# A change to a kernel

A Trainium2 kernel in Tile. Each change is traced through the code before it is run; then its result is given, and at the end why.

## The inputs

From the reference program:

~~~python
D_MODEL = 1024
BATCH = 1
SEQ = 512
DEPTH = 1
N_MEM = 256
D_FF = 2816
NORM_EPS = 1e-6
NEG_INF = -1e30
FORCE_SCORE = 1e4
NSA_HEADS = 8
NSA_GROUPS = 2
NSA_HPG = NSA_HEADS // NSA_GROUPS
NSA_HEAD_DIM = 64
CMP_BLOCK = 32
CMP_STRIDE = 16
CMP_HIDDEN = 256
SEL_BLOCK = 64
SEL_TOPK = 16
WINDOW = 512
WIN_QBLOCK = 128
SEL_QCHUNK = 16
REL_BUCKETS = 32
REL_MAX_DIST = 128
DN_HEADS = 4
DN_HEAD_DIM = 128
DN_CONV = 4
DN_CHUNK = 64
X_HEADS = 4
X_HEAD_DIM = 128
N_BRANCH = 3
NSA_Q = NSA_HEADS * NSA_HEAD_DIM
NSA_KV = NSA_GROUPS * NSA_HEAD_DIM
DN_W = DN_HEADS * DN_HEAD_DIM
X_W = X_HEADS * X_HEAD_DIM
IN_SPLITS = (NSA_Q, 6 * NSA_KV, 3 * NSA_HEADS, 3 * DN_W, DN_HEADS, DN_HEADS, DN_W, X_W)
IN_WIDTH = NSA_Q + 6 * NSA_KV + 3 * NSA_HEADS + 3 * DN_W + 2 * DN_HEADS + DN_W + X_W
kernel_name = "hybrid_nsa_deltanet_memory_macaron_block"
~~~

The reference program's inputs, by name, type and shape:

~~~text
x: float32 [1, 512, 1024]
mem: float32 [1, 256, 1024]
ffn1_pre_norm: float32 [1, 1024]
ffn1_w_gate: float32 [1, 1024, 2816]
ffn1_w_up: float32 [1, 1024, 2816]
ffn1_w_down: float32 [1, 2816, 1024]
ffn1_post_norm: float32 [1, 1024]
mix_pre_norm: float32 [1, 1024]
w_in: float32 [1, 1024, 3872]
cmp_pos_k: float32 [1, 32, 64]
cmp_pos_v: float32 [1, 32, 64]
cmp_k_w1: float32 [1, 2048, 256]
cmp_k_w2: float32 [1, 256, 64]
cmp_v_w1: float32 [1, 2048, 256]
cmp_v_w2: float32 [1, 256, 64]
rel_bias: float32 [32, 8]
dn_conv_w: float32 [1, 4, 1536]
dn_a_log: float32 [1, 4]
dn_dt_bias: float32 [1, 4]
dn_out_norm: float32 [1, 128]
mem_norm: float32 [1, 1024]
w_mem_kv: float32 [1, 1024, 1024]
w_branch_nsa: float32 [1, 512, 1024]
w_branch_dn: float32 [1, 512, 1024]
w_branch_mem: float32 [1, 512, 1024]
w_branch_gate: float32 [1, 1024, 3072]
w_out: float32 [1, 1024, 1024]
mix_post_norm: float32 [1, 1024]
ffn2_pre_norm: float32 [1, 1024]
ffn2_w_gate: float32 [1, 1024, 2816]
ffn2_w_up: float32 [1, 1024, 2816]
ffn2_w_down: float32 [1, 2816, 1024]
ffn2_post_norm: float32 [1, 1024]
~~~

## The kernel

This version passes the check below. Parts that the changes do not touch are left out, as marked.

~~~python
import contextlib
import math
import numpy as np
import concourse.bass as bass
import concourse.tile as tile
from concourse import mybir
from concourse._compat import with_exitstack
F32 = mybir.dt.float32
F32R = mybir.dt.float32r
BF16 = mybir.dt.bfloat16
I32 = mybir.dt.int32
AF = mybir.ActivationFunctionType
OP = mybir.AluOpType
AX = mybir.AxisListType
P = 128
D = 1024
KT = 8
TB = 4
SEQ = 512
NMEM = 256
DFF = 2816
FT = DFF // P
NH = 8
# ... lines 24 to 30 left out
PRM = {'order': ['i', 'a', 'w', 'c01', 'h01', 'c00', 'c10', 'c02', 'r0', 'h00', 'h02', 'c12', 'k0', 'h10', 'c22', 'l0', 'c11', 'h11', 'h12', 'r1', 'z', 'k1', 'c21', 'l1', 'h22', 'b0', 'c20', 'h21', 'e0', 'r2', 'h20', 'c32', 'd00', 'l2', 'c31', 'h31', 'k2', 'r3', 'c30', 'd01', 'l3', 'b1', 'd02', 'x0', 's00', 'e1', 'd10', 'h32', 'x1', 'd11', 'h30', 's01', 's02', 's03', 'q0', 'p0', 'o0', 'k3', 'p1', 'q3', 'p2', 'p3', 'd12', 's10', 'p4', 'q1', 'p5', 's11', 'p6', 'p7', 's12', 'q2', 'f', 's13', 'o1'], 'dma': {'l': 'sync', 'b': 'sync', 'd': 'scalar', 'c': 'sync', 'r': 'sync'}, 'off': {'h31': 400, 'h00': 20, 'r1': 50, 'h32': 50, 'h11': 200, 'h12': 200, 'd10': 100, 'A01': 100, 'A10': 100, 'A11': 100, 'A20': 100, 'A31': 100, 'A21': 200, 'x0': 20, 'x1': 20, 'C2': 50, 'L': 200, 'S310': 400, 'S001': 20, 'S311': 400, 'A30': 100, 'r0': 400, 'd02': 20, 's11': 50, 'V20': 400, 'l3': 100, 'q1': 20, 'f': 400, 'l1': 20, 'h20': 100, 'h22': 100, 'r3': 50, 'P010': 100, 'y': 100, 'h02': 50, 'S101': 20, 'A00': 100, 'Q0': 50, 'Q1': 50, 'Q2': 50, 'Q3': 50, 'P110': 400, 'V31': 50, 'd01': 200, 'o0': 400, 'p0': 50, 'p1': 50, 'p2': 50, 'p4': 50, 'p5': 50, 'p6': 50, 'p7': 50, 'b1': 20, 'h01': 100, 'M15': 20, 'P201': 400, 'e0': 100, 'e1': 100, 'o1': 20, 'q0': 50, 'q2': 20, 'h21': 20, 'd11': 50, 'p3': 50}, 'ph': 'e', 'po': 'ss', 'xpd': (0, 1, 2), 'order2': ['K1', 'K0', 'B', 'M10', 'C3', 'Q0', 'C0', 'Q1', 'S000', 'S001', 'P001', 'C1', 'P000', 'S010', 'C2', 'S011', 'V00', 'P010', 'S100', 'P011', 'S110', 'Q2', 'V01', 'P100', 'S101', 'W0', 'P101', 'S111', 'Q3', 'M12', 'V10', 'P110', 'S200', 'P111', 'S210', 'V11', 'P200', 'M14', 'S201', 'M15', 'P201', 'S211', 'W1', 'V20', 'P210', 'M11', 'P211', 'V21', 'S301', 'S300', 'W2', 'P301', 'S311', 'P300', 'L', 'M13', 'S310', 'G0', 'V30', 'P310', 'G2', 'M16', 'P311', 'V31', 'W3', 'A00', 'M00', 'M17', 'A01', 'G1', 'U0', 'A10', 'M05', 'A11', 'G3', 'A30', 'A31', 'U1', 'U3', 'M03', 'A20', 'A21', 'U2', 'M07', 'M22', 'M02', 'M20', 'M24', 'M06', 'M27', 'M21', 'M01', 'M26', 'M23', 'M04', 'M25'], 'order0': ['d0', 'p0', 'n0', 't0', 'd1', 'k2', 'k0', 'p2', 'p3', 'k1', 'n1', 'v', 'k3', 't1'], 'order3': ['s2', 's3', 's7', 's6', 's1', 's5', 's0', 's4', 'd01', 'd00', 'g', 'p0', 'd10', 'n0', 't0', 'd11', 'p1', 'n1', 't1'], 't3': (('mm', 'r'), ('e', 's')), 'pool': {'W2': 2, 's13': 3, 'k0': 0, 'k1': 0, 'k2': 0, 'k3': 2, 'p3': 1, 'C0': 0, 'C1': 0, 'C2': 0, 'C3': 2, 'S310': 0, 'L': 3, 'd11': 3, 'p0': 1, 'p1': 1, 'p2': 1, 'p4': 2, 'p5': 1, 'p6': 1, 'p7': 1, 'S311': 0, 'h01': 0, 'h00': 0, 'h02': 0, 'h10': 0, 'h11': 0, 'h12': 0, 'h22': 0, 'h21': 0, 'h20': 0, 'h31': 0, 'h30': 3, 'h32': 0, 'i': 2, 'P011': 2, 'c21': 0, 'd01': 2, 'S000': 0, 'S001': 0, 'S010': 0, 'S011': 0, 'S100': 0, 'S101': 0, 'S110': 0, 'S111': 0, 'S200': 0, 'S201': 0, 'S210': 0, 'S211': 0, 'S300': 0, 'S301': 0, 'M24': 2, 'G2': 2, 'A01': 0, 'M10': 2, 'M15': 2, 'M12': 2, 'M14': 2, 'M13': 2, 'M17': 2, 'M11': 2, 'M16': 2, 'M23': 0, 'M27': 3, 'M01': 2, 'M00': 2, 'M03': 0, 'M07': 2, 'M06': 0, 'M22': 2, 'M04': 2, 'M20': 2, 'M26': 3, 'M02': 0, 'M21': 2, 'M25': 2, 'M05': 2, 'c11': 1, 'o1': 3, 'P000': 2, 'P001': 1, 'P010': 2, 'P100': 2, 'P101': 2, 'P110': 2, 'P111': 2, 'P200': 2, 'P201': 2, 'P210': 2, 'P211': 2, 'P301': 0, 'P300': 2, 'P310': 2, 'P311': 2, 'c12': 0, 'b1': 1, 'x0': 0, 'x1': 0, 'V21': 0, 'c30': 0, 'c01': 0, 'c02': 0, 'c00': 0, 'c10': 0, 'c22': 0, 'c20': 0, 'c31': 0, 'c32': 0, 's01': 3, 'A31': 0, 'd12': 0, 'y': 2, 'G0': 2, 'G1': 2, 'G3': 2, 'U3': 0, 'W3': 2, 'r1': 2, 's12': 3, 'U2': 0, 'Q0': 2, 'Q1': 2, 'Q2': 2, 'Q3': 1, 's00': 3, 's02': 2, 's03': 3, 's10': 3, 's11': 3, 'e1': 2, 'd00': 1, 'U0': 0, 'U1': 0, 'l2': 0}, 'pool3': {'d00': 3, 'd01': 3, 'd10': 3, 'd11': 3, 'p1': 2, 't1': 3, 't0': 3, 's5': 2, 's7': 2, 's1': 2, 's0': 2, 's3': 2, 's6': 2, 's2': 2, 's4': 2, 'q0': 1}, 'pool0': {}, 'off0': {'p3': 20, 'n1': 50, 't1': 100}, 'off3': {'s1': 20, 's5': 200, 'g': 200, 't0': 400}, 'tt': ('e', 's'), 'order_s': ['t00', 'w10', 'w00', 't01', 't02', 'w01', 't03', 'w11', 'R0', 'F000', 'x', 't13', 'F101', 't10', 't11', 'F200', 't12', 'R1', 'c', 'F110', 'F211', 'F011'], 't0': ('e', 's'), 'rs': ((0, 1), (0, 0)), 'ra': (1, 1), 'warm': 8, 'pools': {'F000': 0, 'F101': 2, 'F200': 2, 'F011': 2, 'F110': 2, 'F211': 2, 'w10': 0, 'w11': 0, 't00': 0, 't01': 0, 't02': 0, 't03': 0, 't13': 0, 't10': 0, 't11': 0, 't12': 0, 'w00': 0, 'w01': 0}, 'ptc': 'vvs', 'cva': 'v', 'offs': {'t13': 100, 'R1': 400}, 'vnc': 's', 'sp3': 0, 'hsc': 'vv', 'sf2': 4, 'psc': 'vvvv', 'sp1': 0, 'vbs': 'v', 't1c': 'vs'}
class Body:
    def __init__(self, ctx, tc, a, out, tap):
        self.tc, self.nc, self.a, self.out, self.tap = tc, tc.nc, a, out, tap
        pool = lambda name, **k: ctx.enter_context(tc.tile_pool(name=name, **k))
        self.sp = pool("sp", bufs=2)
        self.cp = pool("cp", bufs=1)
        self.ring, self.ringi = None, 0
        self.nload, self.pool_every = 0, 0
        self.tp = pool("tp", bufs=2)
        self.wp = pool("wp", bufs=1)
        self.wx, self.nx = None, 0
# ... lines 43 to 45 left out
        wm = self.tp.tile([P, 512], BF16, tag="tmpb", bufs=2, name="wm")
# ... lines 47 to 50 left out
        pw = self.bank("o", "warm")
        for _ in range(PRM.get("warm", 10)):
            nc.tensor.matmul(pw, wm[:, :P], wm, start=True, stop=True)
        self.cst = self.cp.tile([P, C_END], F32, name="cst")
        nc.sync.dma_start(self.cst[:, :P], a["consts"][:, :P])
        x = self.load_x(a["x"], tbs=(0, 1))
        self.ident = self.cst[:, C_ID : C_ID + P]
        self.gpre = self.sp.tile([P, 4, KT], F32, name="gpre", bufs=1)
        self.msk = self.sp.tile([P, 9], F32, name="msk", bufs=1)
        nc.sync.dma_start(self.gpre, a["gains_pre"])
        self.x0 = x
        self.dmaq = 0
    def bank(self, tag, name):
        return self.ps.tile([P, 512], F32, tag=tag, bufs=self.BANKS[tag], name=name)
# ... lines 65 to 70 stand in the diff
    WB, WX = (4, 3, 3), (2, 2, 1)
    def wload(self, src, n=512, lo=None):
        nc = self.nc
        wp, (r, h, l) = self.wp, self.WB
        self.nx += 1
        if self.wx is not None and self.nx % 3 == 0:
            wp, (r, h, l) = self.wx, self.WX
        ring = self.ring if self.ring and self.ringi >= 0 else (None, None)
        new = lambda i, tag, dt, bufs: wp.tile([P, n], dt, tag=tag, name=tag, bufs=bufs) if ring[i] is None else ring[i][:, self.ringi % KT]
        raw, hi = new(0, "wraw", F32, r), new(1, "whi", F32R, h)
        if lo is None:
            lo = wp.tile([P, n], F32R, tag="wlo", name="wlo", bufs=l)
        self.ringi += 1
        nc.sync.dma_start(raw, src)
        nc.scalar.copy(hi, raw)
        self.nload += 1
        eng = nc.gpsimd if self.pool_every and self.nload % self.pool_every == 0 else nc.vector
        eng.tensor_tensor(lo, raw, hi.bitcast(F32), op=OP.subtract)
        return hi, lo
# ... lines 90 to 96 left out
    def split(self, hi, lo, src):
        self.nc.scalar.copy(hi, src)
        self.nc.vector.tensor_tensor(lo, src, hi.bitcast(F32), op=OP.subtract)
    def rsqrt(self, ss, n, scale, eps, name):
# ... lines 101 to 103 left out
        v.tensor_scalar(m, ss, float(scale), float(eps), op0=OP.mult, op1=OP.add)
# ... lines 105 to 114 left out
    def norm(self, xs, tbs, spread=False):
# ... lines 116 to 119 left out
            jk = self.tp.tile([P, D], BF16, tag="tmpa", bufs=2, name="junk")
# ... lines 121 to 128 left out
    def transp(self, xs, which, hi, lo, tbs, tags=("e",), ks=range(KT)):
# ... lines 130 to 140 left out
    def normT(self, xs, which, hi, lo, tbs, tags=("e",)):
        self.norm(xs, tbs)
        self.transp(xs, which, hi, lo, tbs, tags)
    def copy(self, eng, out, src):
        (self.nc.scalar.copy if eng == "s" else self.nc.vector.tensor_copy)(out, src)
    def scale(self, eng, out, src, r):
# ... lines 147 to 150 left out
    def rowscale(self, xs, tbs, RB, engs, tag, after=None):
# ... lines 152 to 155 left out
            jk = self.tp.tile([P, D], BF16, tag="tmpa", bufs=2, name="junk")
# ... lines 157 to 163 left out
        dg = self.tp.tile([P, n + 1, P], F32, tag="tmpb", bufs=2, name="dg")
# ... lines 165 to 173 left out
    def pn_tiles(self):
        return [self.cp.tile([P, 4, 512], F32, tag=t, name=t + "pn") for t in ("mth", "mtl")]
    def post_gain(self, gname, f, pool):
        gb = pool.tile([P, 2, 512], F32, tag="gb", name="gb", bufs=1)
        self.nc.sync.dma_start(gb.rearrange("p h d -> p (h d)"), self.a[gname].partition_broadcast(P))
        if f != 1.0:
            self.nc.vector.tensor_scalar(gb, gb, float(f), None, op0=OP.mult)
        return gb
    def postnorm(self, acc, x, gb, sc, tbs, store, tmp, pre=None, s2=None, last=False, spread=False, early=False):
        nc = self.nc
        n = len(tbs)
        pre = pre or {}
        if s2 is None:
            s2 = self.sp.tile([P, 2, n], F32, tag="s2", name="s2")
            self.sumsq(acc[0], s2, 0, n)
        else:
            s2 = s2[:, :, tbs[0] % s2.shape[2] :][:, :, :n]
        def gain(h):
            for i in range(n):
                if (h, i) not in pre:
                    t = pre[h, i] = tmp()
                    nc.vector.tensor_tensor(t, acc[h][i], gb[:, h], op=OP.mult)
        if last or early:
            gain(0)
        self.sumsq(acc[1], s2, 1, n)
# ... lines 199 to 201 left out
        nc.vector.tensor_tensor(ss, s2[:, 0], s2[:, 1], op=OP.add)
        if last:
            gain(1)
        r = self.rsqrt(ss, n, sc * sc / D, EPS, "rp")
# ... lines 206 to 209 left out
        for i, b in enumerate(tbs):
            for h in range(2):
                c = slice(h * 512, h * 512 + 512)
                if spread:
                    nc.scalar.activation(pre[h, i], pre[h, i], AF.Copy, scale=r[:, i : i + 1])
                    nc.gpsimd.tensor_tensor(x[b][:, c], x[b][:, c], pre[h, i], op=OP.add)
                else:
                    nc.vector.scalar_tensor_tensor(x[b][:, c], pre[h, i], r[:, i : i + 1], x[b][:, c], op0=OP.mult, op1=OP.add)
                if last:
# ... lines 219 to 246 stand in the diff
        n = 4 * len(ws)
        for k in range(n):
            wh, wl = ws[k // 4]
# ... lines 250 to 267 stand in the diff
            for k in range(kts - lag, kts):
                mm(i, k)
    def load_x(self, src, x=None, after=None, tbs=range(TB)):
        if x is None:
            ts = [self.tp.tile([P, 2, D], F32, tag=t, name=t, bufs=1) for t in ("xa", "xb")]
            x = [ts[b // 2][:, b % 2] for b in range(TB)]
        for b in tbs:
            i = self.nc.sync.dma_start(x[b], src[b * P : (b + 1) * P])
            if after is not None:
                self.order(i, after)
        return x
# ... lines 279 to 281 left out
    def xt(self):
        return (self.cp.tile([P, KT, SEQ], F32R, tag="xth", name="xth"),
                self.cp.tile([P, KT, SEQ], F32R, tag="xtl", name="xtl"))
    def mem_norm(self):
        mh = self.cp.tile([P, KT, NMEM], F32R, tag="mth", name="mth")
        ml = self.cp.tile([P, KT, NMEM], F32R, tag="mtl", name="mtl")
        xm = self.tp.tile([P, 2, D], F32, tag="xa", name="xm", bufs=1)
        self.nc.sync.dma_start(xm, self.a["mem"].rearrange("(b p) d -> p b d", p=P))
        self.normT([xm[:, 0], xm[:, 1]], 2, mh, ml, (0, 1))
        return mh, ml
    def mem_k(self, h, mh, ml, d):
        p = self.prod_fm(self.wload2(self.a["mem_k"][h]), mh, ml, slice(0, NMEM))
        self.mem_out(p, d[0][:, h * NMEM : (h + 1) * NMEM])
    def mem_out(self, p, d):
        t = self.tp.tile([P, 512], F32, tag="tmpb", name="mkv", bufs=2)[:, : p.shape[1]]
        self.nc.scalar.copy(t, p)
        self.nc.sync.dma_start(d, t)
    def mem_v(self, mh, ml, d):
        pv = [self.mm("pmv0"), self.mm("pmv1")]
        for k in range(KT):
            wh, wl = self.wload(self.a["mem_v"][0, k])
            for b in range(2):
                t = slice(b * P, b * P + P)
                self.mm3(pv[b], mh[:, k, t], ml[:, k, t], wh, wl, k == 0, k == KT - 1)
        for b in range(2):
            self.mem_out(pv[b], d[1][:, b * 512 : (b + 1) * 512])
    def tm_prod(self, wname, n, uh, ul):
        ps = [self.bank(t, "ptm") for t in ("mm", "mm", "o", "r")]
        for k in range(KT):
            wh, wl = self.wload(self.a[wname][k], n)
# ... lines 312 to 329 left out
    def dn_scalars(self, sm, mp):
# ... lines 331 to 334 left out
        sg = mp.tile([P, TB, 28], F32, name="sg28")
# ... lines 336 to 339 left out
        xa, na, mx, e, z, z2, pl = (t(s) for s in ("xa", "na", "mx", "spe", "spz", "spz2", "spp"))
# ... lines 341 to 357 left out
        gb = mp.tile([P, 32], F32, name="gbt")
        pg = self.bank("e", "pgc")
# ... lines 360 to 385 left out
    T4 = [P, TB, P]
# ... lines 387 to 389 left out
    def dn_head(self, h, s, y, sc, dp, d):
        nc, v, te = self.nc, self.nc.vector, self.nc.tensor
        beta = sc[2]
        T4, psb = self.T4, self.psb
# ... lines 394 to 417 left out
        T = (dp if s else self.da).tile(T4, F32, tag="qkT"[s::2], name="qkT"[s::2], bufs=4 if s else 1)
# ... lines 419 to 423 left out
    def dn_rows(self, h, sc, d):
        nc, g = self.nc, self.nc.gpsimd
        sg, gc, beta, nbg, dr = sc
# ... lines 427 to 435 left out
    def dn_lt(self, h, d, dp):
        nc, v, g, te = self.nc, self.nc.vector, self.nc.gpsimd, self.nc.tensor
# ... lines 438 to 461 left out
    def dn_subst(self, h, dp):
# ... lines 463 to 468 left out
        B = self.da.tile([NB, 2, 16, 16], F32, tag="Bi", name="Bi", bufs=1)
# ... lines 470 to 483 left out
    def dn_double(self, h, st, Dc, dp):
        nc, v, g, te = self.nc, self.nc.vector, self.nc.gpsimd, self.nc.tensor
        T4, psb = self.T4, self.psb
# ... lines 487 to 495 left out
    def dn_level(self, h, k, st, dp):
        nc, v, te = self.nc, self.nc.vector, self.nc.tensor
        T4, psb = self.T4, self.psb
# ... lines 499 to 504 left out
        for i in range(2):
            p = psb("s", "pt1")[:, :, :64]
            T1.append(dp.tile(T4, F32, tag="T1", name="T1", bufs=2))
# ... lines 508 to 531 left out
    def dn_states(self, h, n, st, nbg, dp, R):
        nc, v, te = self.nc, self.nc.vector, self.nc.tensor
# ... lines 534 to 536 left out
        ps, po, S = R["p"], R["o"], R["S"]
# ... lines 538 to 542 left out
        for i in range(2):
            te.matmul(ps[i][:, 1], st[h + i]["DT"][:, n], st[h + i]["vb"][:, n], start=True, stop=True)
            vns.append(dp.tile([P, P], F32, tag="vn", name="vn", bufs=4))
            (nc.scalar.copy if PRM.get("vnc", "s") == "s" else v.tensor_copy)(vns[i], ps[i][:, 1])
        S2 = [None, None]
        for i in range(2) if n < 3 else ():
            te.matmul(ps[i][:, 2], st[h + i]["kd"][:, n], vns[i], start=True, stop=True)
            S2[i] = dp.tile([P, P], F32, tag="S", name="S", bufs=4)
            if n:
                v.scalar_tensor_tensor(S2[i], S[i], st[h + i]["gl"][:, n : n + 1], ps[i][:, 2], op0=OP.mult, op1=OP.add)
            else:
                v.tensor_copy(S2[i], ps[i][:, 2])
        for i in range(2):
            if n:
                te.matmul(po[i][:, n], st[h + i]["qdT"][:, n], S[i], start=True, stop=False)
            te.matmul(po[i][:, n], st[h + i]["QK"][:, n], vns[i], start=not n, stop=True)
        R["S"] = S2
    def dn_out(self, h, po, zg, oh, ol, dp):
        nc, v, te = self.nc, self.nc.vector, self.nc.tensor
# ... lines 562 to 566 left out
        r = self.rsqrt(ss.rearrange("p i n -> p (i n)"), 2 * TB, 1.0 / P, EPS, "dor")
        for i in range(2):
            on = dp.tile(self.T4, F32, tag="on", name="on", bufs=2)
            pt = self.psb(("r", "o")[i], "pot")
            for n in range(TB):
                v.scalar_tensor_tensor(on[:, n], po[i][:, n], r[:, i * TB + n : i * TB + n + 1], zg[:, n, h + i], op0=OP.mult, op1=OP.mult)
                te.transpose(pt[:, n], on[:, n], self.ident)
            pt = pt.rearrange("p n d -> p (n d)")
# ... lines 575 to 586 stand in the diff
        n = self.RR // 16
        def part(i):
# ... lines 589 to 599 stand in the diff
            else:
                nc.sync.dma_start(dc[:, c], rp[::16])
        return dt, dc, part
    def tbl(self, dt, h, pool):
        t = pool.tile([P, SEQ], F32, tag="tbl", name="tbl", bufs=3)
        f = dt[h].rearrange("p x -> (p x)")
        n = self.RR
        for o in range(0, P, n):
            self.nc.sync.dma_start(t[o : o + n], bass.AP(tensor=f.tensor, offset=f.offset + 127 - o, ap=[[RL - 1, n], [1, SEQ]]))
        return t
    def cmp_bias(self, dc, src, op_):
        CB = op_.tile([P, TB, 4, 2, 32], F32, name="CB")
        for a in range(8):
            o = dc.offset + 7 - a
            self.nc.sync.dma_start(src[16 * a : 16 * a + 16], bass.AP(tensor=dc.tensor, offset=o, ap=[[NJ, 16], [16 * NJ, NH], [1, 56]]))
# ... lines 615 to 617 left out
    def cmp_in(self, which, uh, ul, cm):
# ... lines 619 to 621 left out
        X = cm.tile([P, 16, 2, 32], F32, name=f"X{which}")
        nc.gpsimd.memset(X, 0.0)
        p = self.prod_fm(self.wload2(self.a["w_cmp"][which]), uh, ul)
        for par in range(2):
            q = slice(64 * par, 64 * par + 64)
            for g in range(2):
                ev = p[64 * g : 64 * g + 64].rearrange("p (c m r) -> p m c r", m=8, r=2)
                for hf in range(2):
                    nc.vector.tensor_tensor(X[q, 8 * hf : 8 * hf + 8, g, :31], ev[:, :, hf : hf + 31, par],
                                            pos[q, 8 * hf : 8 * hf + 8, None].to_broadcast([64, 8, 31]), op=OP.add)
# ... lines 632 to 725 left out
    def nsa_soft(self, i, g, br, A, K, tb, sg, ap_):
        nc, v, te = self.nc, self.nc.vector, self.nc.tensor
# ... lines 728 to 746 left out
    def nsa_pt(self, Pm, ap_):
        nc, v, te = self.nc, self.nc.vector, self.nc.tensor
        PT = ap_.tile([P, 1280], F32, tag="PT", name="PT", bufs=2)
        for bank, kbs in enumerate(((0,), (1, 3), (2,))):
# ... lines 751 to 756 left out
            dst = PT[:, bank * 512 : bank * 512 + o]
            (nc.scalar.copy if PRM.get("ptc", "svs")[bank] == "s" else v.tensor_copy)(dst, pt[:, :o])
        return PT
    def nsa_pv(self, i, br, po, pts, vt):
        te = self.nc.tensor
# ... lines 762 to 767 left out
    def mem_soft(self, h, pr, mq, kT, PT, ap_):
        nc, v, te = self.nc, self.nc.vector, self.nc.tensor
# ... lines 770 to 784 left out
        pt = self.bank("s", "pmt")
        for kb in range(2):
            for q in range(2):
                te.transpose(pt[:, (2 * kb + q) * P : (2 * kb + q + 1) * P], Pm[:, q, kb * P : kb * P + P], self.ident)
        nc.scalar.copy(PT[:, :, pr * 256 : pr * 256 + 256], pt.rearrange("p (k q) -> p k q", k=2))
    def mem_pv(self, h, PT, vt, oh, ol):
        p = self.bank("r", "pmo")
        for kb in range(2):
            self.nc.tensor.matmul(p, vt[:, kb, h * P : h * P + P], PT[:, kb], start=kb == 0, stop=kb == 1)
        self.split(oh[:, h], ol[:, h], p)
    def merge_tile(self, br, j, uh, ul, oh, ol, mg, first):
        nc, v = self.nc, self.nc.vector
        pg = self.prod_fm(self.wload2(self.a["w_gate"][br * 8 + j]), uh, ul)
        t = self.tp.tile([P, SEQ], F32, tag="tmpa", bufs=2, name="tg")
        nc.scalar.activation(t, pg, AF.Tanh, scale=0.5)
        pp = self.prod_fm([self.wload(self.a["w_br"][br, j])], oh, ol)
        if first:
            return v.scalar_tensor_tensor(mg[:, j], t, 1.0, pp, op0=OP.add, op1=OP.mult)
        t2 = self.tp.tile([P, SEQ], F32, tag="tmpb", bufs=2, name="tg2")
        v.scalar_tensor_tensor(t2, t, 1.0, pp, op0=OP.add, op1=OP.mult)
        return nc.gpsimd.tensor_tensor(mg[:, j], mg[:, j], t2, op=OP.add)
    def tasks(self, task, order, pool0="", key=""):
        for t in order:
            off = PRM.get("off" + key, {}).get(t, 0)
            self.pool_every = PRM.get("pool" + key, {}).get(t, 2 if pool0 and t[0] not in pool0 else 0)
            with contextlib.ExitStack() as x:
                if off:
                    x.enter_context(self.tc.high_priority(offset=off))
                task[t[0]](*map(int, t[1:]))
    def run(self):
# ... lines 815 to 831 stand in the diff
            task = {
                "t": feat,
                "w": lambda i, c: pre[i].append(self.wload(a["ffn1_" + "gu"[i]][0][:, c * 512 : c * 512 + 512])),
                "x": lambda: self.load_x(a["x"], x, tbs=(2, 3)),
                "c": consts,
# ... lines 837 to 874 stand in the diff
        self.wx = None
        with tc.tile_pool(name="mx", bufs=1) as mp:
            big = self.tp.tile([P, 2 * D], F32, tag="xb", name="big", bufs=1)
            zg = self.tp.tile([P, TB, 4, P], F32, tag="xa", name="zg", bufs=1)
            odh = self.cp.tile([P, 4, SEQ], F32R, tag="mth", name="odh")
            odl = self.cp.tile([P, 4, SEQ], F32R, tag="mtl", name="odl")
            vt = big[:, :1024].rearrange("p (b c) -> p b c", b=TB)
            qT = [mp.tile([P, SEQ], F32, name=f"qT{i}") for i in range(4)]
            self.cw = mp.tile([P, 12, 4], F32, name="cw")
            self.dnog = mp.tile([P, 1], F32, name="dnog")
            def proj(dst, w, scale=1.0):
                p = self.prod_fm(self.wload2(w), uh, ul)
                nc.scalar.activation(dst, p, AF.Copy, scale=scale)
            with tc.tile_pool(name="cm", bufs=1) as cmp_, tc.tile_pool(name="da", bufs=1) as self.da, tc.tile_pool(name="dn", bufs=1) as dp:
                st, ys, Xs, R, E, sc = [{} for _ in range(4)], {}, {}, [{}, {}], {}, []
# ... lines 890 to 893 left out
                task = {
                    "i": lambda: E.update(sm=self.in_vs(uh, ul, mp, vt)),
                    "w": small,
                    "a": lambda: sc.extend(self.dn_scalars(E["sm"], mp)),
                    "z": lambda: self.in_z(uh, ul, zg),
                    "c": conv,
                    "h": lambda h, s: self.dn_head(h, s, ys[h, s], sc, dp, st[h]),
                    "r": lambda h: self.dn_rows(h, sc, st[h]),
                    "l": lambda h: self.dn_lt(h, st[h], dp),
                    "k": lambda h: self.dn_qk(h, st[h], dp),
                    "b": lambda i: R[i].update(Dc=self.dn_subst(2 * i, dp)),
                    "e": lambda i: self.dn_double(2 * i, st, R[i]["Dc"], dp),
                    "d": lambda i, k: self.dn_level(2 * i, k, st, dp),
# ... lines 907 to 915 left out
                sg = sc[0]
                self.tap("odh", odh)
            with tc.tile_pool(name="at", bufs=1) as ap_:
# ... lines 919 to 922 left out
                with tc.tile_pool(name="at2", bufs=1) as a2:
# ... lines 924 to 941 left out
                    def out(i):
                        q = slice(64 * (i % 2), 64 * (i % 2) + 64)
                        te = nc.tensor
                        te.matmul(E["po"], vbd[q], PTc[q, i // 2], start=False, stop=True, skip_group_check=True)
                        self.split(onh[:, i], onl[:, i], E["po"])
                    def mem_q(h):
                        E["G", h] = a2.tile([P, SEQ], F32, tag="mq", name="mq", bufs=2)
                        proj(E["G", h], a["w_mq"][h])
                    def mem_s(h, pr):
                        if pr == 0:
                            E["A", h] = a2.tile([P, 2, SEQ], F32, tag="PT", name="PTm", bufs=2)
                        self.mem_soft(h, pr, E["G", h], mkT, E["A", h], a2)
                    def mem_o(h):
                        if not om:
                            om.extend(self.cp.tile([P, 4, SEQ], F32R, tag=t, name="o" + t) for t in ("mth", "mtl"))
                        self.mem_pv(h, E["A", h], mvt, *om)
                    def merge(br, j):
                        src = ((onh, onl), (odh, odl), om)[br]
                        E["mark"] = self.merge_tile(br, j, uh, ul, *src, mg, j not in done)
                        done.add(j)
                    task = {
                        "K": lambda br: E.update({("K", br): self.k_stack(br, uh, ul, a2)}),
                        "M": merge, "B": bias_cmp, "L": load_mem,
                        "C": lambda qb: self.cmp_probs(qb, qT, kbd, E["CB"], sg, PTc, a2),
                        "Q": lambda i: E.update({("Q", i): self.q_stack(i, qT)}),
                        "S": soft, "V": pv, "W": out, "G": mem_q, "A": mem_s, "U": mem_o,
                        "P": lambda i, br, g: E.update({("P", i, br, g): self.nsa_pt(E.pop(("S", i, br, g)), a2)}),
                    }
                    self.pool_every = 2
                    self.tasks(task, PRM["order2"], "M")
                    mark = E["mark"]
                    self.pool_every = 0
                with tc.tile_pool(name="mo", bufs=1) as ap2:
                    self.tap("mg", mg)
                    mgh = ap2.tile([P, KT, SEQ], F32R, name="mgh")
                    mgl = ap2.tile([P, KT, SEQ], F32R, name="mgl")
                    x = self.load_x(dx1, after=mark)
# ... lines 979 to 986 stand in the diff
                        self.down_half(mgh, mgl, "w_out", KT, (2 * i, 2 * i + 1), accs[i][h], h)
                    def gain():
                        E["gb"] = self.post_gain("mix_post", 1.0, ap2)
                    def sums(i):
                        E["s", i] = self.sp.tile([P, 2, 2], F32, tag="s2", name="s2")
                        self.sumsq(accs[i][0], E["s", i], 0, 2)
                    def post(i):
                        t = (2 * i, 2 * i + 1)
                        self.postnorm(accs[i], x, E["gb"], 0.5, t, dx2, lambda: next(pres), E.get(("pre", i)), E.get(("s", i)))
                    task = {
                        "s": lambda j: self.split(mgh[:, j], mgl[:, j], mg[:, j]),
                        "d": down, "g": gain, "q": sums, "p": post,
                        "n": lambda i: self.rowscale(x, (2 * i, 2 * i + 1), RB, (PRM.get("sp3", 0) >> i & 1,) * 2, PRM["t3"][i][0]),
                        "t": lambda i: self.transp(x, 3, xh, xl, (2 * i, 2 * i + 1), PRM["t3"][i]),
                    }
# ... lines 1002 to 1022 stand in the diff
            (tbs, acc), (_, c) = parts
            self.postnorm(acc, x, gb, 1.0, tbs, self.out, tmp, last=True)
            for i in range(2):
                self.postnorm([c[0][i : i + 1], c[1][i : i + 1]], x, gb, 1.0, (2 + i,), self.out, tmp, last=True, spread=i == 0)
def host_layout(i):
    def wA(w):
        k, f = w.shape
# ... lines 1030 to 1035 left out
    a["mem"] = i["mem"][0]
    for n in (1, 2):
        a[f"ffn{n}_g"] = wA(i[f"ffn{n}_w_gate"][0])
        a[f"ffn{n}_u"] = wA(i[f"ffn{n}_w_up"][0])
        a[f"ffn{n}_d"] = wB(i[f"ffn{n}_w_down"][0])
        a[f"ffn{n}_post"] = i[f"ffn{n}_post_norm"][0]
    pre = [i["ffn1_pre_norm"][0], i["mix_pre_norm"][0], i["mem_norm"][0], i["ffn2_pre_norm"][0]]
    a["gains_pre"] = np.stack([g.reshape(KT, P).T for g in pre], axis=1)
# ... lines 1044 to 1049 left out
    a["w_vs"] = vs.reshape(KT, P, 288)
# ... lines 1051 to 1053 left out
    a["mem_k"] = wA(i["w_mem_kv"][0][:, :512])
# ... lines 1055 to 1088 left out
    a["masks"] = m
    return {k: np.ascontiguousarray(v) for k, v in a.items()}
@with_exitstack
def layer(ctx, tc, a, out, tap):
    Body(ctx, tc, a, out, tap).run()
TAPS = None
def kernel(**inputs):
    import concourse.bacc as bacc
# ... lines 1097 to 1103 stand in the diff
    out = nc.dram_tensor("out_0_dram", (SEQ, D), F32, kind="ExternalOutput").ap()
    def tap(name, t, shape=None):
        if TAPS is None or (TAPS and name not in TAPS):
            return
        o = nc.dram_tensor(f"tap_{name}", shape or t.shape, F32, kind="ExternalOutput").ap()
        nc.gpsimd.dma_start(o, t.bitcast(F32) if t.dtype != F32 else t)
    with tile.TileContext(nc) as tc:
        layer(tc, args, out, tap)
    r = run_bass_kernel_spmd(nc, [arrays], core_ids=[0])
    return r.results[0]["out_0_dram"].reshape(1, SEQ, D)
~~~

## The check

Each version is built for the chip and then run in the instruction-level simulator with its race detector on. The run must end, and the outputs must be finite and agree with the reference within bounds. A version can fail by a data race, a semaphore race, a deadlock, NaN or inf, wrong values, a read of memory that it has not written, or a refusal by the build. The simulator fills memory that was never written with NaN and refuses most reads of bytes that still belong to an earlier tile. Tile gives a tile its slot at its first write; tiles of one tag take their slots in the order in which the code first writes them, while other ready work may be reordered; a deadlock over slots is found when the kernel is built.

## Change 1, to the kernel above

~~~diff
--- before.py
+++ after.py
@@ -65,6 +65,8 @@
     BANKS = dict(mm=2, e=2, s=2, r=1, o=1)
     def mm(self, name="pmm"):
         return self.bank("mm", name)
+    def bank4(self, i):
+        return [self.bank(t, "acc_" + t) for t in (("mm", "mm", "o", "r"), ("e", "e", "s", "s"))[i]]
     def bank8(self):
         b = lambda t: self.bank(t, "acc_" + t)
         return [b("mm"), b("mm"), b("o"), b("r")], [b("e"), b("e"), b("s"), b("s")]
@@ -219,28 +221,128 @@
                     nc.sync.dma_start(store[b * P : (b + 1) * P, c], x[b][:, c])
             if not last:
                 nc.sync.dma_start(store[b * P : (b + 1) * P], x[b])
-    def ffn_up(self, n, xh, xl, RB, fp, split_f):
-        Hh = fp.tile([P, FT, SEQ], F32R, name="Hh")
-        Hl = fp.tile([P, FT, SEQ], F32R, name="Hl")
-        for t in (slice(0, 256), slice(256, 512)):
-            for f in range(split_f):
-                self.ffn_tile(n, f, t, xh, xl, RB, Hh, Hl, ("o", "r") if f % 2 else ("mm", "mm"))
-        for f in range(split_f, FT):
-            self.ffn_tile(n, f, slice(0, 512), xh, xl, RB, Hh, Hl)
-        return Hh, Hl
-    def ffn_tile(self, n, f, t, xh, xl, RB, Hh, Hl, tags=("mm", "mm"), pre=None):
+    def ffn_tile(self, n, f, t, xh, xl, RB, H, banks=None, tags=("mm", "mm"), pre=None):
         nc = self.nc
         w = t.stop - t.start
-        pg, pu = self.bank(tags[0], "pg")[:, :w], self.bank(tags[1], "pu")[:, :w]
+        pg, pu = banks or (self.bank(tags[0], "pg")[:, :w], self.bank(tags[1], "pu")[:, :w])
         for i, (p, nm) in enumerate(((pg, "g"), (pu, "u"))):
             self.prod_fm(pre[i] if pre else self.wload2(self.a[f"ffn{n}_{nm}"][f]), xh, xl, t, p)
         sg = self.tp.tile([P, SEQ], F32, tag="tmpa", bufs=2, name="sg")[:, :w]
         nc.vector.tensor_tensor(sg, pg, RB[:, t], op=OP.mult)
         nc.scalar.activation(sg, sg, AF.Silu)
         nc.gpsimd.tensor_tensor(sg, sg, RB[:, t], op=OP.mult)
-        hf = self.tp.tile([P, SEQ], F32, tag="tmpb", bufs=2, name="hf")[:, :w]
-        nc.vector.tensor_tensor(hf, sg, pu, op=OP.mult)
-        self.split(Hh[:, f, t], Hl[:, f, t], hf)
+        nc.vector.tensor_tensor(H[:, f, t], sg, pu, op=OP.mult)
+    OFFW = 48
+    T_B11, T_B21, T_B22, T_T1, T_T2, T_T3, T_T4 = range(7)
+    S_A11, S_A12, S_A22, S_S3, S_S1, S_S4, S_S2 = range(7)
+    def fast_set(self, tiles):
+        n, o = 7 * 512, self.OFFW
+        h, l = tiles if len(tiles) > 1 else (tiles[0], tiles[0][:, n:])
+        return [x[:, o : o + n].rearrange("p (q c) -> p q c", q=7) for x in (h, l)]
+    def fast_tokens(self, xh, xl, RB, hi, lo, room):
+        nc, v = self.nc, self.nc.vector
+        T4 = [P, 4, 256]
+        b11, b21, b22, t1, t2, t3, t4, b12 = f = [room[:, 2 * i : 2 * i + 2].rearrange("p a (b t) -> p (a b) t", t=256) for i in range(8)]
+        def quarter(dst, i, j, neg=False):
+            c = (slice(None), slice(4 * i, 4 * i + 4), slice(256 * j, 256 * j + 256))
+            nc.gpsimd.tensor_tensor(dst, xh[c].bitcast(F32), xl[c].bitcast(F32), op=OP.add)
+            rb = RB[:, None, 256 * j : 256 * j + 256].to_broadcast(T4)
+            if neg:
+                v.scalar_tensor_tensor(dst, dst, -1.0, rb, op0=OP.mult, op1=OP.mult)
+            else:
+                v.tensor_tensor(dst, dst, rb, op=OP.mult)
+        def split(i):
+            nc.scalar.copy(hi[:, i], f[i])
+            v.tensor_tensor(lo[i], f[i], hi[:, i].bitcast(F32), op=OP.subtract)
+        def one():
+            quarter(b12, 0, 1)
+            quarter(b11, 0, 0, True)
+            v.tensor_tensor(t1, b12, b11, op=OP.add)
+            quarter(b22, 1, 1)
+            v.tensor_tensor(t3, b12, b22, op=OP.subtract)
+            quarter(b21, 1, 0)
+        def two():
+            split(0)
+            v.tensor_tensor(t2, b22, t1, op=OP.subtract)
+            split(5)
+            v.tensor_tensor(t4, b21, t2, op=OP.subtract)
+            split(4)
+        def three():
+            for i in (1, 3, 6, 2):
+                split(i)
+        return [[(hi[:, i], lo[i]) for i in range(7)], one, two, three]
+    def fast_load(self, n, f, S, X):
+        nc, v = self.nc, self.nc.vector
+        hi, lo = S
+        q, s = X
+        g, u = self.a[f"ffn{n}_g"][f], self.a[f"ffn{n}_u"][f]
+        add = lambda *x: v.tensor_tensor(*x, op=OP.add)
+        nc.sync.dma_start(q[:, 0], g[:, :512])
+        nc.sync.dma_start(q[:, 3], u[:, :512])
+        nc.sync.dma_start(q[:, 2], u[:, 512:])
+        nc.sync.dma_start(q[:, 1], g[:, 512:])
+        for i in range(3):
+            nc.scalar.copy(hi[:, i], q[:, i])
+        add(s, q[:, 3:4].to_broadcast([P, 2, 512]), q[:, 0:3:2])
+        add(q[:, 3], s[:, 1], q[:, 0])
+        v.tensor_tensor(lo[:, :3], q[:, :3], hi[:, :3].bitcast(F32), op=OP.subtract)
+        add(q[:, 2], q[:, 3], q[:, 1])
+        for i, (x, c) in enumerate(((s, slice(3, 5)), (q[:, 2:], slice(5, 7)))):
+            for j in (1, 0) if i else (0, 1):
+                nc.scalar.copy(hi[:, c.start + j], x[:, j])
+            v.tensor_tensor(lo[:, c], x, hi[:, c].bitcast(F32), op=OP.subtract)
+    def fast_tile(self, f, S, T, banks, s7, H):
+        nc, v, te = self.nc, self.nc.vector, self.nc.tensor
+        hi, lo = S
+        a, q7, g, u = banks
+        a, q7, u = a[:, :256], q7[:, :256], u[:, :256]
+        def prod(out, w, t, start=False):
+            th, tl = T[t]
+            for k in range(4):
+                c = slice(k * P, k * P + P)
+                wh, wl = hi[:, w, c], lo[:, w, c]
+                m = lambda x, y, **kw: te.matmul(out, x, y, skip_group_check=True, **kw)
+                m(wh, th[:, k], start=start and k == 0, stop=False)
+                m(wl, th[:, k], start=False, stop=False)
+                m(wh, tl[:, k], start=False, stop=k == 3)
+        prod(a, self.S_A11, self.T_B11, True)
+        nc.scalar.activation(g[:, :256], a, AF.Copy, scale=-1.0)
+        prod(q7, self.S_S3, self.T_T3, True)
+        prod(a, self.S_S2, self.T_T2)
+        nc.scalar.copy(u, a)
+        prod(g[:, :256], self.S_A12, self.T_B21)
+        nc.scalar.copy(s7, q7)
+        prod(a, self.S_S1, self.T_T1)
+        nc.scalar.activation(g[:, 256:], a, AF.Copy, scale=-1.0)
+        prod(u, self.S_A22, self.T_T4)
+        up = self.tp.tile([P, SEQ], F32, tag="tmpb", bufs=2, name="up")
+        v.tensor_tensor(up[:, 256:], a, s7, op=OP.add)
+        v.tensor_tensor(up[:, :256], u, s7, op=OP.add)
+        prod(g[:, 256:], self.S_S4, self.T_B22)
+        sg = self.tp.tile([P, SEQ], F32, tag="tmpa", bufs=2, name="sg")
+        nc.scalar.activation(sg, g, AF.Silu)
+        v.tensor_tensor(H[:, f], sg, up, op=OP.mult)
+    def fast_phase(self, n, f0, xh, xl, RB, H, st):
+        sets = [self.fast_set([st.tile([P, 2 * 7 * 512 + 64], F32R, name="fset")])]
+        hi = st.tile([P, 7, 4, 256], F32R, name="thi")
+        quads = [st.tile([P, 4, 512], F32, name=f"fq{i}") for i in range(2)]
+        sums = st.tile([P, 2, 512], F32, name="fs")
+        s7 = [st.tile([P, 256], F32, name=f"s7{i}") for i in range(2)]
+        lo = [p.tile([P, 2, 4, 256], F32R, tag=t, name="t" + t, bufs=1) for p, t in ((self.tp, "xa"), (self.tp, "xb"), (self.cp, "mth"), (self.cp, "mtl"))]
+        T, *steps = self.fast_tokens(xh, xl, RB, hi, [lo[i // 2][:, i % 2] for i in range(7)], H[:, FT - 16 :])
+        steps[0]()
+        banks = [[self.bank(t, "s" + t) for t in ("mm", "r" if i else "o", "e", "s")] for i in range(2)]
+        for i in range(2):
+            self.ffn_tile(n, f0 + i, slice(0, SEQ), xh, xl, RB, H, banks[i][2:])
+            steps[1 + i]()
+        self.fast_load(n, f0 + 2, sets[0], (quads[0], sums))
+        sets.append(self.fast_set([self.cp.tile([P, KT * SEQ], F32R, tag=g, name="f" + g) for g in ("xth", "xtl")]))
+        self.fast_load(n, f0 + 3, sets[1], (quads[1], sums))
+        for f in range(f0 + 2, FT):
+            i = f % 2
+            self.fast_tile(f, sets[i], T, banks[i], s7[i], H)
+            if f + 2 < FT:
+                self.fast_load(n, f + 2, sets[i], (quads[i], sums))
     def prod_fm(self, ws, xh, xl, t=slice(0, 512), p=None):
         if p is None:
             p = self.mm("pfm")[:, : t.stop - t.start]
@@ -250,18 +352,19 @@
             c = slice((k % 4) * P, (k % 4) * P + P)
             self.mm3(p, wh[:, c], wl[:, c], xh[:, k, t], xl[:, k, t], k == 0, k == n - 1)
         return p
-    def down(self, Hh, Hl, wname, kts, tbs, acc):
-        for h in range(2):
-            self.down_half(Hh, Hl, wname, kts, tbs, acc[h], h)
-    def down_half(self, Hh, Hl, wname, kts, tbs, acc, h, lor=()):
+    def hsplit(self, H, Hh, Hl, k, t):
+        self.split(Hh[:, k], Hl[:, k], H[:, k, t])
+    def down_half(self, Hh, Hl, wname, kts, tbs, acc, h, lor=(), step=None, t0=0):
         lag = len(lor) and len(lor) + 1
         ws = {}
         def mm(i, k):
-            t = slice(tbs[i] * P, tbs[i] * P + P)
+            t = slice(tbs[i] * P - t0, tbs[i] * P - t0 + P)
             self.mm3(acc[i], Hh[:, k, t], Hl[:, k, t], *ws[k], k == 0, k == kts - 1)
         for k in range(kts):
             lo = lor[k - kts + lag - 1] if k > kts - lag else None
             ws[k] = self.wload(self.a[wname][h, k], lo=lo)
+            if step:
+                step(k)
             for i in range(1 if k >= kts - lag else len(tbs)):
                 mm(i, k)
         for i in range(1, len(tbs)):
@@ -575,12 +678,12 @@
             nc.scalar.activation(oh[:, h + i], pt, AF.Copy, scale=self.dnog)
             v.scalar_tensor_tensor(ol[:, h + i], pt, self.dnog, oh[:, h + i].bitcast(F32), op0=OP.mult, op1=OP.subtract)
     RR = 64
-    def bias_table(self, fp):
+    def bias_table(self, room):
         nc = self.nc
         rb = self.sp.tile([33, NH], F32, name="rb", bufs=1)
         nc.gpsimd.memset(rb[32:33], NEG)
         nc.sync.dma_start(rb[:32], self.a["rel_bias"])
-        rw = fp.tile([33, NH, 16], F32, name="rw")
+        rw = room[:33, 8, :128].rearrange("p (h r) -> p h r", h=NH)
         nc.gpsimd.tensor_copy(rw, rb[:, :, None].to_broadcast([33, NH, 16]))
         dt = self.dr.tile([NH, self.RR, RL], F32, name="dtb")
         dc = self.dr.tile([NH, 16 * NJ], F32, name="dtc")
@@ -589,11 +692,11 @@
             o, w = ((0, RL), (RL, 16 * NJ))[i // 2]
             w = w // 2
             c = slice(i % 2 * w, i % 2 * w + w)
-            oneh = fp.tile([33, w], F32, tag="oneh", name="oneh", bufs=2)
+            oneh = room[:33, 2 * i, :w]
             nc.sync.dma_start(oneh, self.a["onehot"][:, o + c.start : o + c.stop])
-            p = self.bank("e", "prb")[:, :w]
+            p = self.bank("or"[i % 2], "prb")[:, :w]
             nc.tensor.matmul(p, rw.rearrange("p h r -> p (h r)"), oneh, start=True, stop=True)
-            rp = fp.tile([P, w], F32, tag="rp", name="rp", bufs=2)
+            rp = room[:, 2 * i + 1, :w]
             nc.vector.tensor_copy(rp, p)
             if i < 2:
                 nc.sync.dma_start(dt[:, :, c].rearrange("h (r q) x -> (h r) q x", q=n), rp[:, None, :].to_broadcast([P, n, w]))
@@ -815,17 +918,17 @@
         nc, tc, a = self.nc, self.tc, self.a
         dx1 = self.dr.tile([SEQ, D], F32, name="dx1")
         dx2 = self.dr.tile([SEQ, D], F32, name="dx2")
-        with tc.tile_pool(name="wx1", bufs=1) as self.wx, tc.tile_pool(name="f1", bufs=1) as fp:
+        with tc.tile_pool(name="f1", bufs=1) as fp, contextlib.ExitStack() as x1:
             x = self.x0
             xh, xl = self.xt()
-            RB = fp.tile([P, SEQ], F32, tag="gb", name="RB", bufs=1)
-            H = [fp.tile([P, FT, SEQ], F32R, name="H" + c) for c in "hl"]
+            RB = self.cp.tile([P, SEQ], F32, name="RB")
+            H = fp.tile([P, FT, SEQ], F32, name="H")
             pre, last = {0: [], 1: []}, {}
             def feat(i, k):
                 last[i] = self.transp(x, 0, xh, xl, (2 * i, 2 * i + 1), PRM["t0"], (2 * k, 2 * k + 1))
             def tile(f, i, tags):
                 t = slice(256 * i, 256 * i + 256) if i < 2 else slice(0, 512)
-                self.ffn_tile(1, f, t, xh, xl, RB, *H, (("mm", "mm"), ("o", "r"))[tags], None if f or i else pre)
+                self.ffn_tile(1, f, t, xh, xl, RB, H, None, (("mm", "mm"), ("o", "r"))[tags], None if f or i else pre)
             def consts():
                 nc.sync.dma_start(self.cst[:, P:], a["consts"][:, P:])
                 nc.sync.dma_start(self.msk, a["masks"])
@@ -837,38 +940,52 @@
                 "R": lambda i: self.rowscale(x, (2 * i, 2 * i + 1), RB, PRM["rs"][i], "es"[i], PRM["ra"][i] and last.get(i)),
                 "F": tile,
             }
-            self.tasks(task, PRM["order_s"], key="s")
-            self.pool_every = 0
-            for f in range(int(max(t[1] for t in PRM["order_s"] if t[0] == "F")) + 1, FT):
-                tile(f, 2, 0)
-                if f == 6:
-                    dt, dc, part = self.bias_table(fp)
-                    part(0)
-                elif f in (10, 14, 18):
-                    part(f // 4 - 1)
-            mh, ml = self.mem_norm()
-            b4, c4 = self.bank8()
-            acc = [[b4[:2], b4[2:]], [c4[:2], c4[2:]]]
-            lor = [fp.tile([P, 512], F32R, tag=t, name="lor", bufs=2) for t in ("oneh", "oneh", "rp")]
+            with tc.tile_pool(name="wx0", bufs=1) as self.wx:
+                self.tasks(task, PRM["order_s"], key="s")
+                self.pool_every = 0
+                f0 = int(max(t[1] for t in PRM["order_s"] if t[0] == "F")) + 1
+                dt, dc, part = self.bias_table(H[:, 6:])
+                for i in range(4):
+                    part(i)
+                while f0 % 2:
+                    tile(f0, 2, 0)
+                    f0 += 1
+            self.wx = None
+            with tc.tile_pool(name="st1", bufs=1) as st:
+                self.fast_phase(1, f0, xh, xl, RB, H, st)
+            dw = x1.enter_context(tc.tile_pool(name="dw1", bufs=1))
+            self.wx = x1.enter_context(tc.tile_pool(name="wx1", bufs=1))
+            Hh, Hl = (dw.tile([P, FT, 256], F32R, name="H" + c) for c in "hl")
+            mem, acc = [], []
+            lor = [dw.tile([P, 512], F32R, tag="lor", name="lor", bufs=3) for _ in range(3)]
             tmp = lambda: self.tp.tile([P, 512], F32, tag="tmpb", bufs=2, name="pn")
             dmkv = self.dr.tile([2, P, 1024], F32, name="dmkv")
-            x = self.load_x(a["x"])
             uh, ul = self.xt()
-            gb = self.post_gain("ffn1_post", 0.5, fp)
+            gb = self.post_gain("ffn1_post", 0.5, dw)
             def post(b):
                 i = b // 2
                 tbs = (b,) if i else (0, 1)
                 self.postnorm([h[b % 2 : b % 2 + len(tbs)] for h in acc[i]], x, gb, 1.0, tbs, dx1, tmp, early=i)
             def down(i):
+                nonlocal x
+                def step(k):
+                    self.hsplit(H, Hh, Hl, k, slice(256 * i, 256 * i + 256))
+                    if k == 4 and not i:
+                        mem.extend(self.mem_norm())
                 for h in range(2):
-                    self.down_half(*H, "ffn1_d", FT, (2 * i, 2 * i + 1), acc[i][h], h, lor if i and h else ())
+                    if not h:
+                        b4 = self.bank4(i)
+                        acc.append([b4[:2], b4[2:]])
+                    self.down_half(Hh, Hl, "ffn1_d", FT, (2 * i, 2 * i + 1), acc[i][h], h, lor if i and h else (), None if h else step, 256 * i)
+                if not i:
+                    x = self.load_x(a["x"])
             task = {
                 "d": down,
                 "p": post,
                 "n": lambda i: self.norm(x, (2 * i, 2 * i + 1), bool(PRM.get("sp1", 0) >> i & 1)),
                 "t": lambda i: self.transp(x, 1, uh, ul, (2 * i, 2 * i + 1), (("mm", "r"), ("e", "s"))[i]),
-                "k": lambda h: self.mem_k(h, mh, ml, dmkv),
-                "v": lambda: self.mem_v(mh, ml, dmkv),
+                "k": lambda h: self.mem_k(h, *mem, dmkv),
+                "v": lambda: self.mem_v(*mem, dmkv),
             }
             self.tasks(task, PRM["order0"], key="0")
             self.pool_every = 0
@@ -979,8 +1096,7 @@
                     self.ring = (ap2.tile([P, KT, SEQ], F32, name="woraw"), None)
                     b4, c4 = self.bank8()
                     accs = [[b4[:2], b4[2:]], [c4[:2], c4[2:]]]
-                    *pres, RB = [t[:, i] for t in self.pn_tiles() for i in range(4)]
-                    pres = iter(pres + pres[:1])
+                    pres = iter([t[:, i] for t in self.pn_tiles() for i in range(4)])
                     xh, xl = self.xt()
                     E = {}
                     def down(i, h):
@@ -1002,21 +1118,34 @@
                     self.tasks(task, PRM["order3"], key="3")
                     self.ring = None
                     self.pool_every = 0
-        with tc.tile_pool(name="wx2", bufs=1) as self.wx, tc.tile_pool(name="f2", bufs=1) as fp:
-            H = self.ffn_up(2, xh, xl, RB, fp, PRM.get("sf2", 3))
+        with tc.tile_pool(name="f2", bufs=1) as fp, contextlib.ExitStack() as x1:
+            H = fp.tile([P, FT, SEQ], F32, name="H")
+            n = PRM["sf2"]
+            with tc.tile_pool(name="wx2", bufs=1) as self.wx:
+                for t in (slice(0, 256), slice(256, 512)):
+                    for f in range(n):
+                        self.ffn_tile(2, f, t, xh, xl, RB, H, None, ("o", "r") if f % 2 else ("mm", "mm"))
+            self.wx = None
+            with tc.tile_pool(name="st2", bufs=1) as st:
+                self.fast_phase(2, n, xh, xl, RB, H, st)
+            dw = x1.enter_context(tc.tile_pool(name="dw2", bufs=1))
+            self.wx = x1.enter_context(tc.tile_pool(name="wx3", bufs=1))
+            Hh, Hl = (dw.tile([P, FT, 256], F32R, name="H" + c) for c in "hl")
             x = self.load_x(dx2)
             b4, c4 = self.bank8()
             self.ring = (self.cp.tile([P, KT, SEQ], F32, tag="xth", name="ringr"), self.cp.tile([P, KT, SEQ], F32R, tag="xtl", name="ringh"))
             self.ringi = -6
             parts = (((0, 1), [b4[:2], b4[2:]]), ((2, 3), [c4[:2], c4[2:]]))
-            lor = fp.tile([P, 3, 512], F32R, name="lor")
+            lor = dw.tile([P, 3, 512], F32R, name="lor")
             lor = [lor[:, i] for i in range(3)]
             lo4 = self.cp.tile([P, 4, 512], F32R, tag="mtl", name="lo4")
             lor += [lo4[:, i] for i in range(4)]
             for tbs, acc in parts:
                 for h in range(2):
-                    self.down_half(*H, "ffn2_d", FT, tbs, acc[h], h, lor if h and tbs[0] else ())
-            gb = self.post_gain("ffn2_post", 0.5, fp)
+                    t0 = tbs[0] * P
+                    step = (lambda k: self.hsplit(H, Hh, Hl, k, slice(t0, t0 + 256))) if h == 0 else None
+                    self.down_half(Hh, Hl, "ffn2_d", FT, tbs, acc[h], h, lor if h and t0 else (), step, t0)
+            gb = self.post_gain("ffn2_post", 0.5, dw)
             pre = self.cp.tile([P, 4, 512], F32, tag="mth", name="pre")
             pre = iter([pre[:, i % 4] for i in range(8)])
             tmp = lambda: next(pre)
@@ -1097,7 +1226,7 @@
     from concourse.bass_utils import run_bass_kernel_spmd
     inputs = {k: np.asarray(v) for k, v in inputs.items()}
     arrays, args = {}, {}
-    nc = bacc.Bacc("TRN2", target_bir_lowering=False, num_devices=1)
+    nc = bacc.Bacc("TRN2", target_bir_lowering=False, num_devices=1, dynamic_dma_scratch_size=2048)
     for name, v in host_layout(inputs).items():
         arrays[f"in_{name}_dram"] = v
         args[name] = nc.dram_tensor(f"in_{name}_dram", v.shape, mybir.dt.from_np(v.dtype), kind="ExternalInput").ap()
~~~

### Trace

1. The hunks in order.
- `bank4(i)`: four PSUM tiles, tags mm, mm, o, r or e, e, s, s.
- `ffn_up` removed. `ffn_tile` writes fp32 `H[:, f, t]` directly and may take given banks.
- New `fast_set`, `fast_tokens`, `fast_load`, `fast_tile`, `fast_phase`: a seven-product scheme on halves of K and of the tokens. Touches tags xa, xb, mth, mtl, xth, xtl, tmpa, tmpb, pool `st`, `H[:, 6:]`, all eight banks.
- `hsplit`; `down_half` gains `step` and `t0`.
- `bias_table` works in `H[:, 6:]`, banks o and r.
- FFN1: `RB` moves to `cp`; pools wx0, st1, dw1, wx1; `mem_norm` and `load_x` move inside `down(0)`.
- Phase 3 reuses the same `RB`; `pres` has 8 slices.
- FFN2: pools wx2, st2, dw2, wx3.
- DMA scratch set to 2048.

2. Indices. `order_s` has F tasks with f = 0, 1, 2, so f0 = 3; `while f0 % 2` runs tile 3, f0 = 4. FFN2 has `sf2` = 4. `fast_phase` runs `ffn_tile` at f = 4, 5, loads 6 and 7, then loops f = 6..21. Trip f = 6 uses set 0 and loads 8; f = 13 uses set 1 and loads 15; f = 20, 21 load nothing. All 22 rows of `H` are written.

3. Scratch in `H`. `bias_table` uses rows 6..13 for `oneh`, `rp` and row 14 for `rw`. `fast_tokens` uses rows 6..21, two per quarter. `three()` is emitted before `fast_tile(6)`, so every scratch read precedes the overwrite inside one tile. `RL` and `NJ` are left out, so w ≤ 512 is not checkable; the old `lor` of width 512 merely shared those tags.

4. Algebra, with A11 = g[:512], A12 = g[512:], A21 = u[:512], A22 = u[512:] in q0, q1, q3, q2.
- `s[0]` = A21+A11 = S3, `s[1]` = A21+A22 = S1, q3 = S1+A11 = S2, q2 = S2+A12 = S4. Slots 3..6 are S3, S1, S4, S2, matching the constants.
- Tokens: stored b11 = −B11, t1 = B12−B11, t3 = B12−B22, t2 = B22−B12+B11, t4 = B21−t2.
- a = −A11B11, so g-left = A11B11 + A12B21, correct.
- a += S2·t2. u-left = a + A22·t4 + S3·t3. Coefficient of A11: −B11+t2+t3 = 0. A21: t2+t3 = B11. A22: t2+t4 = B21. Correct.
- a += S1·t1. Up-right = a + s7. A11: 0. A21: t2+t1+t3 = B12. A22: t2+t1 = B22. Correct.
- g-right = −a + S4·B22. A11: B11−t2+B22 = B12. A21, A22: −B22+B22 = 0. A12: B22. Correct.
The arithmetic holds if the accumulation onto seeds adds.

5. Does a matmul add onto ScalarE-written PSUM? `nc.scalar.activation(g[:, :256], a, ...)` is followed by `prod(g[:, :256], ...)` with `start=False` throughout. The Trainium skill, PSUM — Partial Sum Buffer, states that ScalarE writes leave the written-bits alone, that a matmul without the first flag adds where the bit is set and overwrites where it is clear, and that a first flag clears the whole bank. `g`, `u` are `banks[i][2:]`. `ffn_tile(n, f0 + i, slice(0, SEQ), ..., banks[i][2:])` writes all 512 columns of both by matmul, setting every bit. Within the loop `start=True` reaches only `a` (mm) and `q7` (o or r), separate tiles and banks. So the bits of g and u stay set for all 16 trips; that priming line closes the question. The group on `a` reopens each trip with `start=True`, and its mid-group reads are ordered by Tile.

6. PSUM slots. `banks` takes mm ×2, o, r, e ×2, s ×2, exactly `BANKS`. Nothing else asks for a bank until the phase ends; `part(0..3)` is emitted earlier. In `down(0)`, `bank4(0)` holds mm, mm, o, r and `mem_norm` transposes through tag e, free by then. `t0` needs mm and r after `p0`; `d1` takes e, e, s, s; `t1` follows `p2`, `p3`. No cycle. Each VectorE op has at most one PSUM input: `a`+`s7` and `u`+`s7` have one, `sg`·`up` has none.

7. Single-slot tags. `lo[0]`, `lo[1]` take xa, xb once x is read by transposes and `rowscale`, both in `order_s`. Set 1 takes xth, xtl after the last readers of `xh`, `xl`: `one()` and the two priming tiles, all emitted earlier. After the phase, xa passes to `xm` at k = 4, then to the reloaded x after `down(0)`; the fast-phase readers finish first. `post` reads the rebound x through `nonlocal`. `mem` is filled in `d0`, before `k2`. `lo[3][:, 1]` is never written and never read. In FFN2 x is reloaded from `dx2` after the phase.

8. Bounds. `fset` has 7232 elements; the low half starts at 3584+48 and ends at 7216. Set 1 slices 48..3632 of 4096. Offset 48 fp32 is aligned. `hi[:, w, c]` has c up to 512.

9. `down_half`. `step(k)` writes `Hh[:, k]` before `mm(i, k)`; lag is 0 on h = 0. For i = 1, t0 = 256 gives slices 0:128 and 128:256. The rewrite for i = 1 follows the reads of i = 0 in one tile. The FFN2 lambda is called inside its own iteration, so `t0` is current.

10. SBUF per partition in the fast phase. The Trainium skill, SBUF — State Buffer, gives 224 KiB active less the descriptor scratch; with 2048 bytes that is 227328.
- `st`: 28928 + 28672 + 16384 + 4096 + 2048 = 80128.
- `H`: 45056.
- `cp`: xth, xtl 32768; mth, mtl 16384; RB 2048 = 51200, plus `cst`.
- `tp`: xa, xb 16384; tmpa 4096; tmpb about 4096 = 24576.
- `wp`: 10 × 2048 = 20480.
Sum 221440, leaving 5888 for `cst` and `sp`. `C_END` and the `rsqrt` tiles are left out, so the total cannot be closed. The old version held 90112 + 10240 + gb 4096 + oneh, rp 8192 = 112640 under a 16 KiB scratch; the new one holds 127232 with 14336 gained, a net 256 bytes more. The old margin is unknown, so this stays open.

11. The down phase holds 45056 + 45056 + 6144 + 4096 + 10240 = 110592, less than before. The mixer phase gains 2048 for RB against 14336 freed. Printed DMAs issue from `nc.sync`; the gpsimd one sits behind `TAPS`, which is None.

12. Operands. GpSimd `quarter` reads SBUF only. F32R outputs by ScalarE copy and VectorE subtract keep the form of `split`. ScalarE writes to PSUM are fp32. With RB separate, `pres` gives 8 slices for 8 uses. The hi/lo products keep near-fp32 accuracy.

13. Weighing. No certain fault appears. Possible ones: SBUF space in the fast phase, open by a few hundred bytes, and a builder objection to seeded accumulation. The riskiest access is `prod(g[:, :256], ...)` adding onto a ScalarE seed, closed by the priming `ffn_tile(..., banks[i][2:])`. The forecast is a pass.

Verdict before the run: it passes the check (chance of passing: 66 in 100).

### Result

The version passed the check. It also gave the right result on a Trainium2 chip.

## Why change 1 passed

A near version deadlocked:

~~~text
DeadlockException: Deadlock detected!
Tile txa_827 (needed by I-927, InstTensorTensor from kernel.py::256) is waiting for a slot of tag 'xa' of pool 'tp' (bufs=1); all of that tag's slots are held by xa_88.
Tile txb_828 (needed by I-1014, InstTensorTensor from kernel.py::256) is waiting for a slot of tag 'xb' of pool 'tp' (bufs=1); all of that tag's slots are held by xb_89.
Tile whi_2876 (needed by I-2879, InstTensorCopy from kernel.py::87) is waiting for a slot of tag 'whi' (without tag= or offset=, a tile's tag is its name) of pool 'wp' (bufs=3); all of that tag's slots are held by whi_2820, whi_2834, whi_2862.
[cut]
~~~

From that version to this one:

~~~diff
--- before.py
+++ after.py
@@ -968,4 +968,5 @@
                 self.postnorm([h[b % 2 : b % 2 + len(tbs)] for h in acc[i]], x, gb, 1.0, tbs, dx1, tmp, early=i)
             def down(i):
+                nonlocal x
                 def step(k):
                     self.hsplit(H, Hh, Hl, k, slice(256 * i, 256 * i + 256))
@@ -978,5 +979,5 @@
                     self.down_half(Hh, Hl, "ffn1_d", FT, (2 * i, 2 * i + 1), acc[i][h], h, lor if i and h else (), None if h else step, 256 * i)
                 if not i:
-                    self.load_x(a["x"], x)
+                    x = self.load_x(a["x"])
             task = {
                 "d": down,
~~~

The tightest place is the hand-over of the single slots of tags xa and xb (`bufs=1`). By the code, xa passes from the first x tile to `lo[0]` ("txa"), to `xm`, to the reloaded x. The deciding rule comes from the check and the message: a tile gets its slot at its first write, and the holder gives it up only after its last access.

The near version called `self.load_x(a["x"], x)`, which writes into the original tiles, so xa_88 and xb_89 stay live through `post` and `transp(x, 1, ...)`. The message shows txa_827 waiting for xa_88 and txb_828 for xb_89. Those later accesses need `acc`, which needs `H` from `fast_tile`, which reads `tl` from `lo`. That is a cycle. The wait on `whi` is likely downstream of the stalled matmuls.

`x = self.load_x(a["x"])` with `nonlocal x` allocates fresh tiles. The first tiles then end with the `order_s` tasks, and `post` sees the new binding. The kernel before the change also reloaded into fresh tiles.

The other exposed place is the `start=False` matmuls onto ScalarE seeds in `g` and `u`. The Trainium skill, PSUM — Partial Sum Buffer, has them add only where the written bit is set. `ffn_tile(..., banks[i][2:])` sets those bits, and the chip run gave the right result.

The trace in hindsight. Step 7 decided it: it followed xa from x to `lo[0]`, `xm` and the reloaded x, and named `nonlocal`. It did not say what reloading into the old tiles would cause. Step 5 closed the seeded accumulation.

Step 10 is false in "a net 256 bytes more". The 127232 recounts as `H` 45056 + `st` 80128 + RB 2048, and the old 112640 rightly holds RB under tag gb, but it leaves out the old `rw` tile of `fp`, 8 × 16 fp32 or 512 bytes. The old sum is then 113152, and the new version comes out 256 bytes smaller, not larger, once the 14336 gained are counted. The sum 221440 recounts, with tag tmpb taken as 4096, since the line that sets `n` of `dg` is left out.

Step 3 is false in calling w ≤ 512 not checkable. The old line `p = self.bank("e", "prb")[:, :w]` cuts w columns from a `[P, 512]` bank in a kernel that passes, so w is at most 512. Step 10's total rested on left-out lines. The result settles SBUF space and the builder's acceptance of seeded accumulation.

To carry over. When a change lends a `bufs=1` tag to a new tile in the middle of a phase, find the last access of the tile that holds the slot and check that it does not depend on the borrower. With a `bufs=1` tag lent like this, a later reload whose users depend on the borrower must allocate a fresh tile and rebind the name, not write into the old one.
